# A change to a kernel

A Trainium2 kernel in raw Bass. Each change is traced through the code before it is run; then its result is given, and at the end why.

## The inputs

From the reference program:

~~~python
D_MODEL = 1024
BATCH = 1
SEQ = 512
DEPTH = 1
GRID_W = 64
CTX_LEN = 256
EPS = 1e-6
N_MOD = 6
SGU_WIDTH = 1024
SGU_CHUNK = 128
SGU_GROUPS = 8
SGU_GROUP_DIM = SGU_WIDTH // SGU_GROUPS
GLA_HEADS = 4
GLA_KEY_DIM = D_MODEL // 2
GLA_VAL_DIM = D_MODEL
GLA_HEAD_K = GLA_KEY_DIM // GLA_HEADS
GLA_HEAD_V = GLA_VAL_DIM // GLA_HEADS
GLA_RANK = 16
GLA_GATE_NORMALIZER = 16.0
GLA_CHUNK = 64
D_FF = 2816
CONV_K = 3
IN_SPLITS = (SGU_WIDTH, SGU_WIDTH, GLA_KEY_DIM, GLA_VAL_DIM, D_MODEL, D_MODEL, GLA_KEY_DIM, GLA_VAL_DIM, 2 * GLA_RANK)
D_IN = sum(IN_SPLITS)
OFF_KVG = sum(IN_SPLITS[:6])
HY_WIDTH = 512
HY_GROUPS = 8
HY_ORDER = 2
HY_EMB = 33
HY_BANDS = (HY_EMB - 1) // 2
HY_FILT_HIDDEN = 64
HY_FAST_DECAY = 0.3
HY_SLOW_DECAY = 1.5
HY_DECAY_TARGET = 1e-2
HY_MAX_DECAY = math.log(HY_DECAY_TARGET) / HY_FAST_DECAY
HY_MIN_DECAY = math.log(HY_DECAY_TARGET) / HY_SLOW_DECAY
HY_COLS = 3 * HY_WIDTH
RW_WIDTH = 512
RW_HEAD = 64
RW_HEADS = RW_WIDTH // RW_HEAD
def setup_inputs(seed=0):
    out = dict(first_inputs(seed))
    for name, value in second_inputs(seed + 1).items():
        if name != "x":
            out[name + "_2"] = value
    return out
def setup_inputs(seed=0):
    import zlib
    import numpy as np
    out = dict(_drawn_inputs(seed))
    spreads = {}
    factors = {'ctx': 3.727,
     'c_ctx': 5.653,
     'b_ada': 4.603,
     'sgu_ln_g': 8.0,
     'sgu_ln_b': 64.0,
     'sgu_b': 4.295,
     'gla_b2': 8.0,
     'gla_norm_g': 4.638,
     'ffn_conv_b': 8.0,
     'hy_conv_b_2': 8.0,
     'hy_filt_b1_2': 3.051,
     'hy_filt_b2_2': 3.416,
     'hy_filt_b3_2': 2.886,
     'hy_sin_freq_2': 8.0,
     'rw_w2_2': 5.973,
     'rw_a0_2': 7.964,
     'rw_a2_2': 2.73,
     'rw_k_k_2': 26.127,
     'rw_k_a_2': 4.957,
     'rw_gn_w_2': 8.0,
     'rw_gn_b_2': 28.816,
     'ln1_b_2': 2.793,
     'ln2_b_2': 2.881}
    for name, (base, spread) in spreads.items():
        noise = np.random.default_rng([zlib.crc32(name.encode()), seed]).standard_normal(out[name].shape)
        drawn = base * np.exp(spread * noise) if base else spread * noise
        out[name] = __import__('jax').numpy.asarray(drawn.astype(out[name].dtype))
    for name, factor in factors.items():
        out[name] = (out[name] * factor).astype(out[name].dtype)
    return out
~~~

## The kernel

This version passes the check below. Parts that the changes do not touch are left out, as marked.

~~~python
import math
from contextlib import ExitStack
import numpy as np
import concourse.bass as bass
from concourse import mybir
F32 = mybir.dt.float32
ACT = mybir.ActivationFunctionType
ALU = mybir.AluOpType
P = 128
D = 1024
L = 512
LC = 256
DT = D // P
TT = L // P
TC = LC // P
HEADS = 4
DK, DV = 128, 256
# ... lines 18 to 20 left out
FT = FF // P
# ... lines 22 to 26 left out
BLK = 256
# ... lines 28 to 47 left out
STREAM = [
    ("ada1", ADA_FIRST), ("lr", 1), ("k", 2), ("q", 2), ("v", 4), ("ada2", ADA_REST), ("r", 4), ("gb", 4),
# ... lines 50 to 52 left out
BLOCK_ORDER, _rest = [], [("ada2", _i) for _i in range(ADA_REST)]
for _name, _n in STREAM:
    for _i in range(0 if _name == "ada2" else _n):
# ... lines 56 to 70 left out
class Progress:
# ... lines 72 to 75 left out
    def stage(self, nc, ctx, name):
        self.signals[name] = Signal(self, name, ctx.enter_context(nc.semaphore(name)))
        return self.signals[name]
    def after(self, *what):
        name, count = self.known[what] if self.known is not None else (next(iter(self.signals)), 1)
        return self.signals[name].sem, count
class Signal:
    def __init__(self, progress, name, sem):
        self.progress, self.name, self.sem, self.count = progress, name, sem, 0
    def did(self, *what):
        self.count += 1
        if what:
            self.note(what)
        return self.sem, 1
    def both(self, *whats):
        self.count += 1
        for what in whats:
            self.note(what)
        return self.sem, 1
    def note(self, what):
        found = self.progress.found
        assert what not in found or what[0] in ("y", "rexp"), what
        found[what] = (self.name, self.count)
    def loaded(self, *what):
        self.count += 16
        self.progress.found[what] = (self.name, self.count)
        return self.sem, 16
# ... lines 103 to 108 left out
def _build(nc, io, progress, ctx):
    after = progress.after
# ... lines 111 to 135 left out
    mod = small[:, 16:80]
# ... lines 137 to 142 left out
    stats_x = small[:, 184:184 + 96].rearrange("p (d h c s) -> p d h c s", d=2, h=4, c=4)
    stats_c = small[:, 280:280 + 48].rearrange("p (d h c s) -> p d h c s", d=2, h=4, c=2)
# ... lines 145 to 153 left out
    ada_sums = [small[:, 512 + BLK * i:512 + BLK * (i + 1)] for i in range(2)]
    job_stats = small[:, 1024:1048].rearrange("p (b c s) -> p b c s", b=2, c=4)
    psum_full = progress.stage(nc, ctx, "psum_full")
# ... lines 157 to 167 left out
    hT = tiles(1, DT)
    ctxT = tiles(2, DT, LC, 0)
    hcT = tiles(2, DT, LC, 2048)
    sq, sqc = hT, hcT
    rstd = tiles(4, 2)
    kT, kcT = tiles(4, HEADS), tiles(4, HEADS, LC, 2048)
    lrT, lrcT = at(4, L, 3072)[0:33], at(4, LC, 3584)[0:33]
    v_tok = tiles(5, TT, D)
    vc_tok = tiles(6, TC, D)
    qT = tiles(6, HEADS, L, 2048)
# ... lines 178 to 181 left out
    q_dec = [tiles(8, HEADS, L, 2048 * d) for d in range(2)]
    k_inv = [tiles(9, HEADS, L, 2048 * d) for d in range(2)]
    kc_inv = [tiles(3, HEADS, LC, 2048 + 1024 * d) for d in range(2)]
    k_tok = [tiles(2, TT, L, 2048 * d) for d in range(2)]
    kc_tok = [tiles(3, TC, L, 1024 * d) for d in range(2)]
    s_gla = [at(6, DV, 2048 + 256 * i) for i in range(8)]
    sm = [[[at(7 if d == 0 else 4, DV, 256 * (4 * h + c)) for c in range(TT)] for h in range(HEADS)]
# ... lines 189 to 205 left out
    work = [scratch[:, L * i:L * (i + 1)] for i in range(2)]
# ... lines 207 to 224 left out
    for s in range(2):
        base = 7168 * s
        sets.append(dict(
# ... lines 228 to 232 left out
            k_tok=at(3, 512, base + 6656).rearrange("p (c f) -> p c f", c=4)))
# ... lines 234 to 265 left out
    order = [(0, 1, 2, 3), (3, 2, 1, 0)]
    JOBS = [(hp, d) for hp in range(HT) for d in range(2)]
    LO, HI = slice(0, 64), slice(64, 128)
    def bank(*name):
        return banks[:, bank_of[name], :]
    @block.tensor
    def _(pe):
        taken = [0]
        def take(*name):
            b = taken[0] % BANKS
            taken[0] += 1
            if b in bank_user:
                pe.wait_ge(*after(*("free",) + bank_user[b]))
            bank_user[b] = name
            bank_of[name] = b
            return banks[:, b, :]
        def weights(name, i):
            n = POSITION[name, i]
            pe.wait_ge(*after("block", n))
            return ring[:, n % RING, :].rearrange("p (k c) -> p k c", c=BLK)
        def weights_done(name, i, *group):
            block_done[POSITION[name, i]] = ("psum",) + group
        def linear(name, b, rhs, rhs_ready, group, tiles_of=(0, 1), kt=DT):
            w = weights(name, b)
            for j in tiles_of:
                t = 2 * b + j
                ps = take(group, t)
                for k in range(kt):
                    pe.wait_ge(*after(rhs_ready, k))
                    mm = pe.matmul(ps, w[:, k, j * P:(j + 1) * P], rhs[:, k, :], start=k == 0, stop=k == kt - 1)
                mm.then_inc(*psum_full.did("psum", group, t))
            weights_done(name, b, group, t)
        def feature_sum(group, src, ready, weight, n=L, kt=DT):
            pe.wait_ge(*after("consts"))
            ps = take(group)
            for k in range(kt):
                pe.wait_ge(*after(ready, k))
                mm = pe.matmul(ps[:, 0:n], weight, src[:, k, :], start=k == 0, stop=k == kt - 1)
# ... lines 304 to 352 left out
        def later_modulation():
            b = ada2_next[0]
            ada2_next[0] += 1
            if 0 <= b - 1 < ADA_REST:
                modulation("ada2", b - 1, [ada_sums])
        def token_major(group, w, b, src, half):
            ps = take(group, b, half)
            for i in range(2):
                tt = 2 * half + i
                for k in range(DT):
                    mm = pe.matmul(ps[:, i * BLK:(i + 1) * BLK], src[:, k, tt * P:(tt + 1) * P], w[:, k, :],
                                   start=k == 0, stop=k == DT - 1)
            mm.then_inc(*psum_full.did("psum", group, b, half))
        def keys(b):
            w = weights("k", b)
            for j in range(2):
                t = 2 * b + j
                for group, src, n in (("kc", hcT, LC), ("k", hT, L)):
# ... lines 371 to 375 left out
            weights_done("k", b, "k", t)
            later_modulation()
        def values(b):
            w = weights("v", b)
            token_major("vc", w, b, hcT, 0)
            token_major("v", w, b, hT, 0)
            token_major("v", w, b, hT, 1)
            weights_done("v", b, "v", b, 1)
            later_modulation()
# ... lines 385 to 389 left out
        def cumulate(group, log_decay, ready, d, cps):
            for h in range(HEADS):
                for cp in range(cps):
                    ps = take(group, d, h, cp)
                    for i in range(2):
                        c = 2 * cp + i
                        pe.wait_ge(*after(ready, d, c))
                        mm = pe.matmul(ps[:, i * CUM:(i + 1) * CUM], log_decay[d][:, c, h * P:(h + 1) * P],
                                       gla_cum[d], start=True, stop=True)
                    mm.then_inc(*psum_full.did("psum", group, d, h, cp))
        def key_tokens(group, src, ready, chunks):
            for d in range(2):
                for c in range(chunks):
                    ps = take(group, d, c)
                    for h in range(HEADS):
                        pe.wait_ge(*after(ready, d, h, c // 2))
                        mm = pe.transpose(ps[:, h * P:(h + 1) * P], src[d][:, h, c * P:(c + 1) * P], ident)
                    mm.then_inc(*psum_full.did("psum", group, d, c))
        def scores(c):
            for d in range(2):
                ps = take("sc", d, c)
                for h in range(HEADS):
                    pe.wait_ge(*after("k_inv", d, h, c // 2))
# ... lines 413 to 418 stand in the diff
            for k in range(DT):
                pe.wait_ge(*after(ready, k))
                mm = pe.matmul(ps[0:32, 0:n], w[:, k, 0:32], src[:, k, :], start=k == 0, stop=k == DT - 1)
            mm.then_inc(*psum_full.did("psum", group))
        weights_done("lr", 0, "lr")
        later_modulation()
        keys(0)
        pe.wait_ge(*after("gla_w2"))
        pe.wait_ge(*after("lrcT"))
        pe.wait_ge(*after("lrT"))
        pe.wait_ge(*after("lr_ones"))
        gates("zc", 0, lrcT, TC)
        gates("zc", 1, lrcT, TC)
        keys(1)
        gates("z", 0, lrT, TT)
        linear("q", 0, hT, "hT", "q")
        later_modulation()
        gates("z", 1, lrT, TT)
        linear("q", 1, hT, "hT", "q")
        later_modulation()
        for d in range(2):
            cumulate("cumc", lac, "lac", d, 1)
        values(0)
        cumulate("cum", la, "la", 0, 2)
        values(1)
        cumulate("cum", la, "la", 1, 2)
# ... lines 445 to 472 stand in the diff
                pe.wait_ge(*after("osq", 2 * h + vt))
                mm = pe.matmul(ps, ones, osq[:, (2 * h + vt) % 4, :], start=vt == 0, stop=vt == 1)
            mm.then_inc(*psum_full.did("psum", "oss", h))
        for h in range(HEADS):
            for vt in range(2):
                ps = take("o", 2 * h + vt)
                vcols = slice(h * DV + vt * P, h * DV + (vt + 1) * P)
                for c in range(TT):
                    pe.wait_ge(*after("sc", c))
                    pe.wait_ge(*after("sm", 0, h, c))
                    pe.wait_ge(*after("sm", 1, h, c))
                    out = ps[:, c * P:(c + 1) * P]
                    pe.matmul(out, v_tok[:, c, vcols], sc[:, c, h * P:(h + 1) * P], start=True, stop=False)
                    for d in range(2):
                        mm = pe.matmul(out, sm[d][h][c][:, vt * P:(vt + 1) * P], q_dec[d][:, h, c * P:(c + 1) * P],
# ... lines 488 to 491 left out
        for b in range(4):
            linear("r", b, hT, "hT", "r")
            later_modulation()
            if b == 0:
                out_sum(HEADS - 1)
        for b in range(4):
            linear("gb", b, hT, "hT", "gb")
            later_modulation()
        for b in range(4):
            linear("br_b", b, oT, "ob", "br_b")
        for b in range(4):
            linear("ga", b, hT, "hT", "ga")
        for b in range(4):
            w = weights("vs", b)
            token_major("vs", w, b, hT, 0)
            token_major("vs", w, b, hT, 1)
            weights_done("vs", b, "vs", b, 1)
        for b in range(4):
            linear("u", b, hT, "hT", "u")
# ... lines 511 to 527 left out
        for b in range(FT // 2):
            for group, base in (("fa", 0), ("fv", 1)):
                w = weights("up", 2 * b + base)
                for j in range(2):
                    ps = take(group, 2 * b + j)
                    for k in range(DT):
                        pe.wait_ge(*after("h2T", k))
                        mm = pe.matmul(ps, w[:, k, j * P:(j + 1) * P], hT[:, k, :], start=k == 0, stop=k == DT - 1)
                    mm.then_inc(*psum_full.did("psum", group, 2 * b + j))
                weights_done("up", 2 * b + base, group, 2 * b + 1)
        def down(name, group, src, ready):
            for b in range(4):
                ps = [take(group, 2 * b + j) for j in range(2)]
                for part in range(3):
                    w = weights(name, 3 * b + part)
                    kt = min(8, FT - 8 * part)
                    for j in range(2):
                        for k in range(kt):
                            pe.wait_ge(*after(ready, 8 * part + k))
                            mm = pe.matmul(ps[j], w[:, k, j * P:(j + 1) * P], src[:, 8 * part + k, :],
                                           start=part == 0 and k == 0, stop=part == 2 and k == kt - 1)
                        if part == 2:
                            mm.then_inc(*psum_full.did("psum", group, 2 * b + j))
                    if part < 2:
                        mm.then_inc(*psum_full.did("psum", group, "part", b, part))
                        weights_done(name, 3 * b + part, group, "part", b, part)
                weights_done(name, 3 * b + 2, group, 2 * b + 1)
# ... lines 555 to 562 left out
        def rwkv_projection(i):
            b = RW_ORDER[i]
            w = weights("rw_in", i)
# ... lines 566 to 576 left out
            weights_done("rw_in", i, "rw", last)
# ... lines 578 to 677 left out
        def chain_u(j, step):
            hp, d = JOBS[j]
            s = sets[j % 2]
            c = order[d][step]
# ... lines 682 to 691 left out
        def chain_sa(j, step):
            s = sets[j % 2]
            c = order[JOBS[j][1]][step]
# ... lines 695 to 700 left out
        def chain_out(j, step):
            hp, d = JOBS[j]
            s = sets[j % 2]
            c = order[d][step]
            pe.wait_ge(*after("sa", j, step))
            if step < 3:
                ps = take("ch", j, step)
                for h in range(2):
                    rows = (LO, HI)[h]
                    pe.matmul(ps[rows, 0:64], s["b_tok"][:, c, rows], sab[:, h, :], start=True, stop=False)
                    mm = pe.matmul(ps[rows, 0:64], s["k_tok"][:, c, rows],
# ... lines 712 to 775 left out
        for hp in range(HT):
# ... lines 777 to 779 left out
        for hp in range(HT):
# ... lines 781 to 784 left out
        for hp in range(HT):
# ... lines 786 to 798 left out
        for o in range(2):
            z, ready = xv_tok, (lambda k: ("xv_tok", k)) if o == 0 else (lambda k: ("z2", k))
            for ft in range(TT):
                for cs in range(2):
                    ps = take("Z", o, cs, ft)
                    for k in range(TT):
                        pe.wait_ge(*after(*ready(k)))
# ... lines 806 to 821 left out
        def half_width(name, group, src, ready):
            for b in range(2):
# ... lines 824 to 826 left out
                for j in range(4):
                    ps = take(group, 4 * b + j)
                    for k in range(HT):
                        pe.wait_ge(*after(ready, k))
                        mm = pe.matmul(ps, w[:, k, j * P:(j + 1) * P], src[:, k, :], start=k == 0, stop=k == HT - 1)
                    mm.then_inc(*psum_full.did("psum", group, 4 * b + j))
                weights_done(name, b, group, 4 * b + j)
# ... lines 834 to 839 left out
        for b in range(FT // 2):
            for group, base in (("fg", 0), ("fu", 1)):
                w = weights("up2", 2 * b + base)
# ... lines 843 to 848 left out
                weights_done("up2", 2 * b + base, group, 2 * b + 1)
# ... lines 850 to 853 left out
    def _(dve):
        V = nc.vector
        def mul(out, a, b):
            return V.tensor_tensor(out, a, b, ALU.mult)
        def stt(out, a, scalar, b, op0, op1):
            return V.scalar_tensor_tensor(out, a, scalar, b, op0, op1)
# ... lines 860 to 863 left out
        now = dve_in["start"]
# ... lines 865 to 876 left out
        def sine_argument(n):
            dve.wait_ge(now.sem, now.count)
            dve.wait_ge(*after("filt_a", n))
            V.tensor_scalar(filt_k, filt_a, 1.0 / turn, magic, ALU.mult, ALU.add).then_inc(*now.did("fk", n))
            dve.wait_ge(*after("fk", n))
            V.tensor_scalar(filt_k, filt_k, -magic, None, ALU.add).then_inc(*now.did("fr", n, -1))
            dve.wait_ge(*after("fr", n, -1))
            for i, part in enumerate(parts):
                stt(filt_a, filt_k, -part, filt_a, ALU.mult, ALU.add).then_inc(*now.did("fr", n, i))
                dve.wait_ge(*after("fr", n, i))
            V.tensor_scalar(filt_a, filt_a, 3.1415925, -3.1415925, ALU.min, ALU.max).then_inc(*now.did("filt_r", n))
        def filters(o):
            for sd in range(2):
                for tt in range(TT):
# ... lines 891 to 894 left out
                    if (sd, tt) == (0, 0):
# ... lines 896 to 898 left out
                        V.tensor_tensor(first, first, skip_row[:, o * HW:(o + 1) * HW], ALU.add).then_inc(
# ... lines 900 to 903 left out
        def modulation_sums(name, b, vectors):
            n = POSITION[name, b]
            w = ring[:, n % RING, :].rearrange("p (k c) -> p k c", c=BLK)
            dve.wait_ge(*after("block", n))
            dve.wait_ge(*after("csil"))
            for k in range(DT):
                for i, sums in enumerate(vectors):
                    out = sums[b % 2]
                    if k:
                        dve.wait_ge(*after(name + "_part", b, i, k - 1))
                        stt(out, w[:, k, :], csil[:, k, i:i + 1], out, ALU.mult, ALU.add).then_inc(
                            *now.did(*(name + "_sums", b, i) if k == DT - 1 else (name + "_part", b, i, k)))
                    else:
                        V.tensor_scalar(out, w[:, k, :], csil[:, k, i:i + 1], None, ALU.mult).then_inc(
                            *now.did(name + "_part", b, i, k))
            block_done[n] = (name + "_sums", b, len(vectors) - 1)
        def modulation_columns(name, b, outs, first):
            dve.wait_ge(*after("psum", name, b))
            t = 2 * b
            for i, (out, what) in enumerate(outs):
                V.tensor_tensor(out[:, first + t:first + t + 2], bank(name, b)[:, 2 * i:2 * i + 2],
                                cols[:, COL["b_ada"] + first + t:COL["b_ada"] + first + t + 2], ALU.add).then_inc(
                    *now.both((what, b), *([("free", name, b)] if i == len(outs) - 1 else [])))
        sine_argument(0)
        dve.wait_ge(*after("filters_out"))
        for o in range(2):
            V.tensor_tensor(fsd[:, o, 0, :], fw4[:, o, 0, :], fw4[:, o, 1, :], ALU.add).then_inc(
# ... lines 931 to 936 left out
        modulation_sums("ada1", 0, ada1_sums)
        modulation_sums("ada1", 1, ada1_sums)
        modulation_columns("ada1", 0, ((mod, "mod"), (modc, "modc")), 0)
        filters(1)
        dve.wait_ge(now.sem, now.count)
        V.memset(lrcT[32:33, :], 1.0).then_inc(*now.did())
        V.memset(lrT[32:33, :], 1.0).then_inc(*now.did("lr_ones"))
        for b in range(2, ADA_FIRST):
            if b > 2:
                modulation_columns("ada1", b - 2, ((mod, "mod"), (modc, "modc")), 0)
            modulation_sums("ada1", b, ada1_sums)
# ... lines 948 to 950 left out
        for b in (ADA_FIRST - 2, ADA_FIRST - 1):
            modulation_columns("ada1", b, ((mod, "mod"), (modc, "modc")), 0)
        g1 = cols[:, COL["norm1_g"]:COL["norm1_g"] + 8]
        dve.wait_ge(*after("modc", ADA_FIRST - 1))
        stt(gs1c, modc[:, 8:16], 1.0, g1, ALU.add, ALU.mult).then_inc(*now.did("gs1c"))
        stt(gs1, mod[:, 8:16], 1.0, g1, ALU.add, ALU.mult).then_inc(*now.did("gs1"))
# ... lines 957 to 959 left out
        for k in range(DT):
            stt(hcT[:, k, :], ctxT[:, k, :], gs1c[:, k:k + 1], rstd[:, 1, 0:LC], ALU.mult, ALU.mult).then_inc(
# ... lines 962 to 965 left out
        for k in range(DT):
            stt(hT[:, k, :], xT[:, k, :], gs1[:, k:k + 1], rstd[:, 0, :], ALU.mult, ALU.mult).then_inc(
                *now.did("hT_scaled", k))
        def later_modulation(b):
            modulation_sums("ada2", b, [ada_sums])
            if b:
                modulation_columns("ada2", b - 1, ((mod, "mod2"),), 16)
        now = dve_in["gla"]
        def log_sigmoid(group, out, d, chunks, first):
            for tt in range(chunks):
                dve.wait_ge(*after("soft", group, d, tt))
                stt(out[d][:, tt, :], bank(group, d, tt), 0.0, soft[(first + tt) % 8], ALU.min, ALU.subtract).then_inc(
                    *now.both(("la" if group == "z" else "lac", d, tt), ("free", group, d, tt)))
        exp_count = [0]
        def decayed(group, d, cps):
            inc = slice(1, P + 1) if d == 0 else slice(0, P)
            for h in range(HEADS):
                for cp in range(cps):
                    e = exp_count[0]
                    exp_count[0] += 1
                    plus, minus = exps[:, e % 2], exps[:, 2 + e % 2]
                    dve.wait_ge(*after("exp", group, d, h, cp))
                    st = stats_c if group == "cumc" else stats_x
                    V.tensor_copy(st[:, d, h, 2 * cp:2 * cp + 2, :], plus[:, :, P + 1:CUM]).then_inc(
                        *now.did("stats", group, d, h, cp))
                    span = slice(2 * cp * P, 2 * (cp + 1) * P)
                    src, dst = (kcT, kc_inv) if group == "cumc" else (kT, k_inv)
                    dve.wait_ge(*after("kcT" if group == "cumc" else "kT", h))
                    if group == "cum":
                        dve.wait_ge(*after("qT", h))
                        mul(q_dec[d][:, h, span].rearrange("p (c t) -> p c t", c=2),
                            qT[:, h, span].rearrange("p (c t) -> p c t", c=2), plus[:, :, inc]).then_inc(
                            *now.did("q_dec", d, h, cp))
# ... lines 999 to 1004 stand in the diff
                dve.wait_ge(*after("psum", "sc", d, c))
                V.tensor_scalar(work[0], bank("sc", d, c), BIG, -BIG, ALU.min, ALU.max).then_inc(
                    *now.both(("clamped", d, c), ("free", "sc", d, c)))
                dve.wait_ge(*after("clamped", d, c))
                out = sc[:, c, :] if d == 0 else work[1]
                mul(out.rearrange("p (h t) -> p h t", h=4), work[0].rearrange("p (h t) -> p h t", h=4),
                    incl[d].unsqueeze(1).to_broadcast([P, 4, P])).then_inc(*now.did("masked", d, c))
                dve.wait_ge(*after("masked", d, c))
            V.tensor_tensor(sc[:, c, :], sc[:, c, :], work[1], ALU.add).then_inc(*now.did("sc", c))
            dve.wait_ge(*after("sc", c))
        later_modulation(0)
        later_modulation(1)
        log_sigmoid("zc", lac, 0, TC, 0)
        log_sigmoid("zc", lac, 1, TC, 2)
        later_modulation(2)
        log_sigmoid("z", la, 0, TT, 4)
        later_modulation(3)
        log_sigmoid("z", la, 1, TT, 8)
        later_modulation(4)
        for d in range(2):
            decayed("cumc", d, 1)
        later_modulation(5)
        decayed("cum", 0, 2)
        later_modulation(6)
        decayed("cum", 1, 2)
# ... lines 1030 to 1065 stand in the diff
            V.reciprocal(r, r).then_inc(*now.did("o_rstd", h))
            dve.wait_ge(*after("o_rstd", h))
            for vt in range(2):
                t = 2 * h + vt
                dve.wait_ge(*after("oT", t))
                stt(oT[:, t, :], oT[:, t, :], col("gla_norm_g", t), r, ALU.mult, ALU.mult).then_inc(
                    *now.did("o_normed", t))
        now = dve_in["mix"]
        for t in range(DT):
            dve.wait_ge(*after("silu_r", t))
            dve.wait_ge(*after("o_normed", t))
            mul(oT[:, t, :], oT[:, t, :], silu_r[:, t, :]).then_inc(*now.did("ob", t))
            if t % 2 and t >= 1:
                later_modulation(9 + t // 2)
        for b in range(13, ADA_REST):
            later_modulation(b)
        modulation_columns("ada2", ADA_REST - 1, ((mod, "mod2"),), 16)
        dve.wait_ge(*after("mod2", ADA_REST - 1))
        stt(gs2, mod[:, 32:40], 1.0, cols[:, COL["norm2_g"]:COL["norm2_g"] + 8], ALU.add, ALU.mult).then_inc(
# ... lines 1085 to 1102 left out
        for n in range(TT):
# ... lines 1104 to 1108 left out
            V.tensor_tensor(vs_tok[:, n, :], vs_tok[:, n, :], ln_b, ALU.add).then_inc(*now.did("vn", n))
# ... lines 1110 to 1113 left out
        for t in range(DT):
# ... lines 1115 to 1119 left out
            V.tensor_tensor(sga[:, t, :], sga[:, t, :], sgb[:, t, :], ALU.add).then_inc(*now.did("merged", t))
        for t in range(DT):
            dve.wait_ge(*after("psum", "w_o", t))
            dve.wait_ge(*after("mod2", ADA_REST - 1))
            stt(xT[:, t, :], bank("w_o", t), mod[:, 16 + t:17 + t], xT[:, t, :], ALU.mult, ALU.add).then_inc(
                *now.both(("x1", t), ("free", "w_o", t)))
        now = dve_in["ffn"]
# ... lines 1127 to 1131 left out
        for k in range(DT):
            stt(hT[:, k, :], xT[:, k, :], gs2[:, k:k + 1], rstd2[:, 0, :], ALU.mult, ALU.mult).then_inc(
                *now.did("h2T_scaled", k))
        for t in range(FT):
            a = acc[:, t % 4, :].rearrange("p (y x) -> p y x", x=GRID)
            dve.wait_ge(*after("conv", t, 0))
            for tap in range(1, 9):
                ky, kx = tap // 3, tap % 3
                stt(a, pads[:, t % 4, ky:ky + ROWS, kx:kx + GRID], col("conv_w", tap * FT + t), a, ALU.mult,
                    ALU.add).then_inc(*now.did("conv", t, tap))
# ... lines 1142 to 1145 left out
        for t in range(DT):
            dve.wait_ge(*after("psum", "down", t))
            stt(xT[:, t, :], bank("down", t), mod[:, 40 + t:41 + t], xT[:, t, :], ALU.mult, ALU.add).then_inc(
# ... lines 1149 to 1152 left out
        for k in range(DT):
            stt(x2T[:, k, :], xT[:, k, :], col("final_norm_g", k), rstd2[:, 1, :], ALU.mult, ALU.mult).then_inc(
                *now.did("x2T", k))
        now = dve_in["rwkv"]
        dve.wait_ge(dve_in["ffn"].sem, dve_in["ffn"].count)
# ... lines 1158 to 1160 left out
        V.tensor_scalar(mix_one, mu, -1.0, 1.0, ALU.mult, ALU.add).then_inc(*now.did("mix_one"))
        V.tensor_scalar(half_ka, ka, 0.5, None, ALU.mult).then_inc(*now.did())
        V.tensor_scalar(rest_ka, ka, -0.5, 1.0, ALU.mult, ALU.add).then_inc(*now.did())
# ... lines 1164 to 1175 left out
        def keys_normalised(hp):
# ... lines 1177 to 1182 left out
            stt(nkkT[:, hp, :], nkkT[:, hp, :], -1.0, n, ALU.mult, ALU.mult).then_inc(*now.did("nkk", hp))
        def mix(i):
            t = RW_TILES[i]
            dve.wait_ge(*after("raw", t))
            V.tensor_tensor(pair_sum[:, i % 2, :], raw[:, i % 3, 0:L], raw[:, i % 3, 2:L + 2], ALU.add).then_inc(
# ... lines 1188 to 1190 left out
            stt(mixed[t], pair_sum[:, i % 2, :], mix_half[:, t:t + 1], mixed[t], ALU.mult, ALU.add).then_inc(
# ... lines 1192 to 1205 left out
        def prepare(j, part):
# ... lines 1207 to 1211 left out
            dve.wait_ge(now.sem, now.count)
            if part == 0:
                dve.wait_ge(*after("a", j))
                V.tensor_scalar(job_t, aT, half_ka[:, hp:hp + 1], rest_ka[:, hp:hp + 1], ALU.mult, ALU.add).then_inc(
# ... lines 1216 to 1218 left out
            if part == 1:
                V.tensor_scalar(job_t, aT, -0.5, -0.5, ALU.mult, ALU.add).then_inc(*now.did("job_t2", j))
# ... lines 1221 to 1224 left out
                else:
                    V.tensor_tensor(kd_sum, kd_sum, kdT, ALU.add).then_inc(*now.did("kd_sum2", hp))
            if part == 2:
# ... lines 1228 to 1230 left out
                if d == 1:
                    stt(kd_sum, kd_sum, col("r_k", hp), rT[:, hp, :], ALU.mult, ALU.mult).then_inc(
# ... lines 1233 to 1246 left out
        def inverse_start(j):
# ... lines 1248 to 1250 left out
            V.tensor_tensor(lt, lt, ident.unsqueeze(1).to_broadcast([P, 8, P]), ALU.add).then_inc(*now.did("lt", j))
# ... lines 1252 to 1260 left out
        def invert_y(j, lv, half):
            dve.wait_ge(*after("psum", "iy", j, lv, half))
            dve.wait_ge(now.sem, now.count)
# ... lines 1264 to 1266 left out
        def chain_start(j, step):
            if step:
                c = order[JOBS[j][1]][step]
# ... lines 1270 to 1274 left out
        def chain_sa(j, step):
            dve.wait_ge(now.sem, now.count)
# ... lines 1277 to 1279 left out
        def chain_end(j, step):
            hp, d = JOBS[j]
            c = order[d][step]
            dve.wait_ge(now.sem, now.count)
            if step < 3:
                dve.wait_ge(*after("psum", "ch", j, step))
                st = job_stats[:, j % 2, c, :]
                s = state[:, j % 2, :]
                if step == 0:
                    V.tensor_scalar(s, bank("ch", j, step)[:, 0:64], st[:, 2:3], None, ALU.mult).then_inc(
                        *now.both(("state", j, 1), ("free", "ch", j, step)))
                else:
                    V.tensor_scalar(state_t, bank("ch", j, step)[:, 0:64], st[:, 2:3], None, ALU.mult).then_inc(
                        *now.both(("state_t", j, step), ("free", "ch", j, step)))
                    dve.wait_ge(*after("state_t", j, step))
                    stt(s, s, st[:, 1:2], state_t, ALU.mult, ALU.add).then_inc(*now.did("state", j, step + 1))
# ... lines 1296 to 1299 left out
            else:
                dve.wait_ge(*after("y_chunk", j - 1, c))
                ins = V.tensor_tensor(y, bank("cy", j, step)[:, 0:P], y, ALU.add)
# ... lines 1303 to 1347 left out
        dve.wait_ge(now.sem, now.count)
        for hp in range(HT):
            dve.wait_ge(*after("psum", "ym", hp))
            dve.wait_ge(*after("y", 2 * hp + 1))
            stt(yT[:, hp, :], bank("ym", hp), -1.0 / RH, yT[:, hp, :], ALU.mult, ALU.add).then_inc(
# ... lines 1353 to 1355 left out
        for hp in range(HT):
# ... lines 1357 to 1360 left out
            stt(yT[:, hp, :], yT[:, hp, :], col("gn_w", hp), r, ALU.mult, ALU.mult).then_inc(*now.did("yn", hp))
            dve.wait_ge(*after("yn", hp))
            dve.wait_ge(*after("bonus", hp))
            stt(yT[:, hp, :], yT[:, hp, :], col("gn_b", hp), rvT[:, hp, :], ALU.add, ALU.add).then_inc(
# ... lines 1365 to 1368 left out
        now = dve_in["hyena"]
        dve.wait_ge(dve_in["rwkv"].sem, dve_in["rwkv"].count)
        V.memset(raw_h[:, :, 0:1], 0.0).then_inc(*now.did())
        V.memset(raw_h[:, :, L + 1:L + 2], 0.0).then_inc(*now.did("raw_zero2"))
        for t in range(12):
            dve.wait_ge(*after("hy0", t))
            stt(hyT[:, t, :], raw_h[:, t % 3, 0:L], col("hy_conv_w", t), hyT[:, t, :], ALU.mult, ALU.add).then_inc(
                *now.did("hy1", t))
            dve.wait_ge(*after("hy1", t))
            stt(hyT[:, t, :], raw_h[:, t % 3, 2:L + 2], col("hy_conv_w", 24 + t), hyT[:, t, :], ALU.mult,
                ALU.add).then_inc(*now.did("hyT", t))
        for o in range(2):
            Hc, Hs = Hcs[o]
            for ft in range(TT):
                p = [prod[:, 4 * (ft % 2) + i, :] for i in range(4)]
                dve.wait_ge(now.sem, now.count)
# ... lines 1385 to 1396 left out
                V.tensor_tensor(Ycs[1][:, ft, :], p[2], p[3], ALU.add).then_inc(*now.did("Y", o, 1, ft))
            for tt in range(TT):
# ... lines 1399 to 1404 left out
                stt(out, bank("conv", o, tt), 1.0 / L, gate, ALU.mult, ALU.mult).then_inc(
                    *now.both(name, ("free", "conv", o, tt)))
        now = dve_in["ffn2"]
        dve.wait_ge(dve_in["hyena"].sem, dve_in["hyena"].count)
# ... lines 1409 to 1412 left out
        for t in range(DT):
# ... lines 1414 to 1418 left out
            V.tensor_tensor(gate_h[:, t, :], gate_h[:, t, :], gate_r[:, t, :], ALU.add).then_inc(
                *now.did("merged2", t))
        for n, group in enumerate(("w_o2", "down2")):
            for t in range(DT):
                dve.wait_ge(*after("psum", group, t))
                stt(x2T[:, t, :], x2T[:, t, :], ALPHA, bank(group, t), ALU.mult, ALU.add).then_inc(
                    *now.both(("res%d" % n, t), ("free", group, t)))
            dve.wait_ge(now.sem, now.count)
# ... lines 1427 to 1437 left out
            for t in range(DT):
                stt(lnc[:, t, :], lnc[:, t, :], col("ln%d_w" % (n + 1), t), r, ALU.mult, ALU.mult).then_inc(
# ... lines 1440 to 1447 left out
    def _(act):
# ... lines 1449 to 1452 left out
        now = act_in["start"]
# ... lines 1454 to 1485 left out
        for g in range(4):
# ... lines 1487 to 1489 left out
            for ft in range(TT):
                act.wait_ge(*after("psum", "H", g // 2, g % 2, ft))
                run(half[:, ft, :], bank("H", g // 2, g % 2, ft), ACT.Copy).then_inc(
# ... lines 1493 to 1495 left out
        for k in range(DT):
            act.wait_ge(*after("hcT_scaled", k))
            run(hcT[:, k, :], hcT[:, k, :], ACT.Identity, bias=modc[:, k:k + 1]).then_inc(*now.did("hcT", k))
        for k in range(DT):
            act.wait_ge(*after("hT_scaled", k))
            run(hT[:, k, :], hT[:, k, :], ACT.Identity, bias=mod[:, k:k + 1]).then_inc(*now.did("hT", k))
        now = act_in["gla"]
        def keys(b):
            for t in (2 * b, 2 * b + 1):
                act.wait_ge(*after("psum", "kc", t))
                run(kcT[:, t, :], bank("kc", t)[:, 0:LC], ACT.Copy).then_inc(*now.both(("kcT", t), ("free", "kc", t)))
                act.wait_ge(*after("psum", "k", t))
                run(kT[:, t, :], bank("k", t), ACT.Copy).then_inc(*now.both(("kT", t), ("free", "k", t)))
        def queries(b):
            for t in (2 * b, 2 * b + 1):
                act.wait_ge(*after("psum", "q", t))
                run(qT[:, t, :], bank("q", t), ACT.Copy, scale=DK ** -0.5).then_inc(
                    *now.both(("qT", t), ("free", "q", t)))
        def evacuate_tokens(group, b, half, dst, func, name):
            act.wait_ge(*after("psum", group, b, half))
            run(dst[:, 2 * half:2 * half + 2, b * BLK:(b + 1) * BLK],
                bank(group, b, half).rearrange("p (i c) -> p i c", i=2), func).then_inc(
                *now.both(name, ("free", group, b, half)))
        def values(b):
            evacuate_tokens("vc", b, 0, vc_tok, ACT.Copy, ("vc_tok", b))
            evacuate_tokens("v", b, 0, v_tok, ACT.Copy, ("v_tok0", b))
            evacuate_tokens("v", b, 1, v_tok, ACT.Copy, ("v_tok", b))
# ... lines 1523 to 1537 left out
        def exponentials(group, d, cps):
            inc = slice(1, P + 1) if d == 0 else slice(0, P)
            for h in range(HEADS):
# ... lines 1541 to 1550 left out
        def key_tokens(group, dst, chunks, name):
            for d in range(2):
                for c in range(chunks):
                    act.wait_ge(*after("psum", group, d, c))
                    run(dst[d][:, c, :], bank(group, d, c), ACT.Copy).then_inc(
                        *now.both((name, d, c), ("free", group, d, c)))
        act.wait_ge(*after("psum", "lrc"))
        act.wait_ge(*after("lr_ones"))
        run(lrcT[0:32, :], bank("lrc")[0:32, 0:LC], ACT.Copy).then_inc(*now.both(("lrcT",), ("free", "lrc")))
        act.wait_ge(*after("psum", "lr"))
        run(lrT[0:32, :], bank("lr")[0:32, :], ACT.Copy).then_inc(*now.both(("lrT",), ("free", "lr")))
        keys(0)
        act.wait_ge(*after("spectrum_stored", 2))
        act.wait_ge(*after("spectrum_stored", 3))
        log_sigmoid(0)
        keys(1)
        log_sigmoid(4)
        queries(0)
        log_sigmoid(8)
        queries(1)
        for d in range(2):
            exponentials("cumc", d, 1)
        values(0)
        exponentials("cum", 0, 2)
        values(1)
# ... lines 1576 to 1591 stand in the diff
                act.wait_ge(*after("o_normed", 2 * (h - 2) + 1))
            run(work[h % 2], bank("oss", h), ACT.Sqrt, scale=1.0 / DV, bias=eps(0)).then_inc(
                *now.both(("o_rms", h), ("free", "oss", h)))
        for h in range(HEADS):
            for t in (2 * h, 2 * h + 1):
                act.wait_ge(*after("psum", "o", t))
                run(oT[:, t, :], bank("o", t), ACT.Copy).then_inc(*now.did("oT", t))
                if h >= 2:
                    act.wait_ge(*after("psum", "oss", h - 2))
                run(osq[:, t % 4, :], bank("o", t), ACT.Square).then_inc(*now.both(("osq", t), ("free", "o", t)))
            if h >= 1:
                output_rms(h - 1)
        now = act_in["mix"]
        def evacuate(group, t, dst, func, name, **kw):
            act.wait_ge(*after("psum", group, t))
            run(dst, bank(group, t), func, **kw).then_inc(*now.both((name, t), ("free", group, t)))
        for t in range(DT):
            evacuate("r", t, silu_r[:, t, :], ACT.Silu, "silu_r")
            if t == 1:
                output_rms(HEADS - 1)
# ... lines 1612 to 1615 left out
        for b in range(4):
            for half in range(2):
                evacuate_tokens("vs", b, half, vs_tok, ACT.Gelu, ("vs", b, half))
# ... lines 1619 to 1629 left out
        now = act_in["ffn"]
        for k in range(DT):
            act.wait_ge(*after("h2T_scaled", k))
            run(hT[:, k, :], hT[:, k, :], ACT.Identity, bias=mod[:, 24 + k:25 + k]).then_inc(*now.did("h2T", k))
# ... lines 1634 to 1637 left out
        for t in range(FT):
# ... lines 1639 to 1641 left out
            run(pads[:, t % 4, 1:1 + ROWS, 1:1 + GRID], bank("fa", t).rearrange("p (y x) -> p y x", x=GRID),
                ACT.Copy).then_inc(*now.both(("pad", t), ("free", "fa", t)))
# ... lines 1644 to 1657 left out
        now = act_in["rwkv"]
# ... lines 1659 to 1664 left out
        def project(i):
# ... lines 1666 to 1668 left out
            evacuate("rw", t, raw[:, i % 3, 1:L + 1], ACT.Copy, "raw")
            act.wait_ge(*after("raw", t))
            run(mixed[t], raw[:, i % 3, 1:L + 1], ACT.Copy, scale=mix_one[:, t:t + 1]).then_inc(
# ... lines 1672 to 1701 left out
        def tokens(j):
            for i, dst in ((0, "b_tok"), (1, "k_tok")):
                act.wait_ge(*after("psum", "tok", j, i))
                run(sets[j % 2][dst], bank("tok", j, i).rearrange("p (c f) -> p c f", c=4), ACT.Copy).then_inc(
                    *now.both(("tok", j, i), ("free", "tok", j, i)))
        def inverse_start(j, half):
            act.wait_ge(*after("psum", "x0", j, half))
            run(X[:, 4 * half:4 * half + 4, :], bank("x0", j, half).rearrange("p (s t) -> p s t", s=4),
                ACT.Copy).then_inc(*now.both(("x", j, 0, half), ("free", "x0", j, half)))
        def invert_xg(j, lv, half):
            for what, dst, name in (("ix", X, "x"), ("ig", sets[j % 2]["g"], "g")):
                act.wait_ge(*after("psum", what, j, lv, half))
                run(dst[:, 4 * half:4 * half + 4, :], bank(what, j, lv, half).rearrange("p (s t) -> p s t", s=4),
                    ACT.Copy).then_inc(*now.both((name, j, lv + 1, half), ("free", what, j, lv, half)))
        def chain_u(j, step):
            act.wait_ge(*after("psum", "cu", j, step))
            run(ub, bank("cu", j, step)[:, 0:P].rearrange("p (h v) -> p h v", h=2), ACT.Copy).then_inc(
# ... lines 1719 to 1721 left out
        for c in range(TT):
            evacuate("vt", c, rv_tok[:, c, :], ACT.Copy, "rv_tok")
# ... lines 1724 to 1743 left out
        for hp in range(HT):
# ... lines 1745 to 1749 left out
        now = act_in["hyena"]
        act.wait_ge(*after("raw_zero2"))
        for t in range(12):
            if t >= 3:
                act.wait_ge(*after("hyT", t - 3))
            evacuate("hy", t, raw_h[:, t % 3, 1:L + 1], ACT.Copy, "hraw")
# ... lines 1756 to 1758 left out
        for c in range(TT):
            evacuate("hvt", c, xv_tok[:, c, :], ACT.Copy, "xv_tok")
        for c in range(TT):
            evacuate("hxt", c, x1_tok[:, c, :], ACT.Copy, "x1_tok")
        now = act_in["ffn2"]
# ... lines 1764 to 1782 left out
    def _(pool):
# ... lines 1784 to 1789 left out
        pool.wait_ge(*after("psum", "kt", 1, 3))
# ... lines 1791 to 1813 left out
    def _(sp):
# ... lines 1815 to 1817 left out
        for n in range(NBLOCKS):
# ... lines 1819 to 1822 left out
            sp.dma_start(ring[:, n % RING, :], io["weights"][n]).then_inc(*slot_loaded[n % RING].loaded("block", n))
# ... lines 1824 to 1866 left out
def _blocks(w, width=BLK):
    k, n = w.shape
    kt = 2048 // width
    rows, colsn = -(-k // (kt * P)) * kt * P, -(-n // width) * width
# ... lines 1871 to 1874 left out
    w = w.reshape(rows // (kt * P), kt, P, colsn // width, width)
    return w.transpose(3, 0, 2, 1, 4).reshape(-1, P, kt * width)
def kernel(**inputs):
# ... lines 1878 to 1886 left out
    streams = {
        "ada1": _blocks(m["w_ada"][:, :2048]), "ada2": _blocks(m["w_ada"][:, 2048:]),
# ... lines 1889 to 1898 left out
    weights = np.stack([streams[name][i] for name, i in BLOCK_ORDER])
# ... lines 1900 to 1923 left out
    arrays = {
        "weights": weights, "cols": table.T, "consts": consts,
# ... lines 1926 to 1945 left out
~~~

## The check

Each version is built for the chip and then run in the instruction-level simulator with its race detector on. The run must end, and the outputs must be finite and agree with the reference within bounds. A version can fail by a data race, a semaphore race, a deadlock, NaN or inf, wrong values, a read of memory that it has not written, or a refusal by the build. The simulator fills memory that was never written with NaN and refuses most reads of bytes that still belong to an earlier tile.

## Change 1, to the kernel above

~~~diff
--- before.py
+++ after.py
@@ -413,6 +413,24 @@
                     mm = pe.matmul(ps[:, h * P:(h + 1) * P], k_inv[d][:, h, c * P:(c + 1) * P],
                                    q_dec[d][:, h, c * P:(c + 1) * P], start=True, stop=True)
                 mm.then_inc(*psum_full.did("psum", "sc", d, c))
+        def added(step, hp):
+            for d in range(2):
+                if step < 2:
+                    c = (step, 1 - step)[d]
+                    keys, vals = kc_tok[d], vc_tok
+                    pe.wait_ge(*after("kc_tok", d, c))
+                    pe.wait_ge(*after("vc_tok", 2 * hp + 1))
+                else:
+                    c = order[d][step - 2]
+                    keys, vals = k_tok[d], v_tok
+                    pe.wait_ge(*after("k_tok", d, c))
+                    pe.wait_ge(*after("v_tok", 2 * hp + 1))
+                ps = take("su", step, d, hp)
+                for i in range(2):
+                    h = 2 * hp + i
+                    mm = pe.matmul(ps[:, i * DV:(i + 1) * DV], keys[:, c, h * P:(h + 1) * P],
+                                   vals[:, c, h * DV:(h + 1) * DV], start=True, stop=True)
+                mm.then_inc(*psum_full.did("psum", "su", step, d, hp))
         w = weights("lr", 0)
         for group, src, ready, n in (("lrc", hcT, "hcT", LC), ("lr", hT, "hT", L)):
             ps = take(group)
@@ -445,28 +463,25 @@
         values(2)
         key_tokens("ktc", kc_inv, "kc_inv", TC)
         scores(0)
+        w = weights("v", 3)
+        token_major("vc", w, 3, hcT, 0)
+        key_tokens("kt", k_inv, "k_inv", TT)
         scores(1)
-        values(3)
+        for step in range(2):
+            added(step, 0)
+            added(step, 1)
+        token_major("v", w, 3, hT, 0)
+        added(2, 0)
+        added(3, 0)
         scores(2)
+        token_major("v", w, 3, hT, 1)
+        weights_done("v", 3, "v", 3, 1)
+        later_modulation()
+        added(4, 0)
+        added(2, 1)
         scores(3)
-        key_tokens("kt", k_inv, "k_inv", TT)
-        for step in range(5):
-            for d in range(2):
-                if step < 2:
-                    c, keys, vals, ready = (step, 1 - step)[d], kc_tok[d], vc_tok, ("kc_tok", d, (step, 1 - step)[d])
-                else:
-                    c = order[d][step - 2]
-                    keys, vals, ready = k_tok[d], v_tok, ("k_tok", d, c)
-                pe.wait_ge(*after(*ready))
-                for hp in range(2):
-                    ps = take("su", step, d, hp)
-                    for i in range(2):
-                        h = 2 * hp + i
-                        for b in range(4):
-                            pe.wait_ge(*after(*(("vc_tok", b) if step < 2 else ("v_tok", b))))
-                        mm = pe.matmul(ps[:, i * DV:(i + 1) * DV], keys[:, c, h * P:(h + 1) * P],
-                                       vals[:, c, h * DV:(h + 1) * DV], start=True, stop=True)
-                    mm.then_inc(*psum_full.did("psum", "su", step, d, hp))
+        added(3, 1)
+        added(4, 1)
         def out_sum(h):
             ps = take("oss", h)
             for vt in range(2):
@@ -999,6 +1014,32 @@
                     mul(dst[d][:, h, span].rearrange("p (c t) -> p c t", c=2),
                         src[:, h, span].rearrange("p (c t) -> p c t", c=2), minus[:, :, 0:P]).then_inc(
                         *now.both(("kc_inv" if group == "cumc" else "k_inv", d, h, cp), ("exp_used", e)))
+        def states(step, hp):
+            for d in range(2):
+                if step < 2:
+                    c, st, group = (step, 1 - step)[d], stats_c, "cumc"
+                else:
+                    c, st, group = order[d][step - 2], stats_x, "cum"
+                dve.wait_ge(*after("psum", "su", step, d, hp))
+                ps = bank("su", step, d, hp)
+                for i in range(2):
+                    h = 2 * hp + i
+                    s = s_gla[4 * d + h]
+                    add = ps[:, i * DV:(i + 1) * DV]
+                    freed = [("free", "su", step, d, hp)] if i else []
+                    dve.wait_ge(*after("stats", group, d, h, c // 2))
+                    if step == 0:
+                        V.tensor_scalar(s, add, st[:, d, h, c, 2:3], None, ALU.mult).then_inc(
+                            *now.both(("s", step, d, h), *freed))
+                    else:
+                        if step >= 2:
+                            dve.wait_ge(*after("sm", d, h, order[d][step - 2]))
+                        t = work[0][:, i * DV:(i + 1) * DV]
+                        dve.wait_ge(now.sem, now.count)
+                        V.tensor_scalar(t, add, st[:, d, h, c, 2:3], None, ALU.mult).then_inc(
+                            *now.both(("s_add", step, d, h), *freed))
+                        dve.wait_ge(*after("s_add", step, d, h))
+                        stt(s, s, st[:, d, h, c, 1:2], t, ALU.mult, ALU.add).then_inc(*now.did("s", step, d, h))
         def scores(c):
             for d in range(2):
                 dve.wait_ge(now.sem, now.count)
@@ -1030,36 +1071,19 @@
         later_modulation(7)
         scores(0)
         scores(1)
-        later_modulation(8)
+        for step in range(2):
+            states(step, 0)
+            states(step, 1)
+        states(2, 0)
+        states(3, 0)
         scores(2)
+        states(4, 0)
+        states(2, 1)
         scores(3)
-        for step in range(5):
-            for d in range(2):
-                if step < 2:
-                    c, st, group = (step, 1 - step)[d], stats_c, "cumc"
-                else:
-                    c, st, group = order[d][step - 2], stats_x, "cum"
-                for hp in range(2):
-                    dve.wait_ge(*after("psum", "su", step, d, hp))
-                    ps = bank("su", step, d, hp)
-                    for i in range(2):
-                        h = 2 * hp + i
-                        s = s_gla[4 * d + h]
-                        add = ps[:, i * DV:(i + 1) * DV]
-                        freed = [("free", "su", step, d, hp)] if i else []
-                        dve.wait_ge(*after("stats", group, d, h, c // 2))
-                        if step == 0:
-                            V.tensor_scalar(s, add, st[:, d, h, c, 2:3], None, ALU.mult).then_inc(
-                                *now.both(("s", step, d, h), *freed))
-                        else:
-                            if step >= 2:
-                                dve.wait_ge(*after("sm", d, h, order[d][step - 2]))
-                            t = work[0][:, i * DV:(i + 1) * DV]
-                            dve.wait_ge(now.sem, now.count)
-                            V.tensor_scalar(t, add, st[:, d, h, c, 2:3], None, ALU.mult).then_inc(
-                                *now.both(("s_add", step, d, h), *freed))
-                            dve.wait_ge(*after("s_add", step, d, h))
-                            stt(s, s, st[:, d, h, c, 1:2], t, ALU.mult, ALU.add).then_inc(*now.did("s", step, d, h))
+        modulation_columns("ada2", 7, ((mod, "mod2"),), 16)
+        states(3, 1)
+        states(4, 1)
+        modulation_sums("ada2", 8, [ada_sums])
         for h in range(HEADS):
             dve.wait_ge(*after("o_rms", h))
             r = work[h % 2]
@@ -1576,16 +1600,24 @@
         exponentials("cum", 1, 2)
         values(2)
         key_tokens("ktc", kc_tok, TC, "kc_tok")
-        values(3)
+        evacuate_tokens("vc", 3, 0, vc_tok, ACT.Copy, ("vc_tok", 3))
         key_tokens("kt", k_tok, TT, "k_tok")
-        act.wait_ge(*after("k_inv", 1, 3, 1))
-        for i in range(TT):
+        def decayed_states(i, hp):
             for d in range(2):
                 c = order[d][i]
-                for h in range(HEADS):
+                for h in (2 * hp, 2 * hp + 1):
                     act.wait_ge(*after("s", 1 + i, d, h))
                     run(sm[d][h][c], s_gla[4 * d + h], ACT.Copy, scale=stats_x[:, d, h, c, 0:1]).then_inc(
                         *now.did("sm", d, h, c))
+        decayed_states(0, 0)
+        decayed_states(0, 1)
+        evacuate_tokens("v", 3, 0, v_tok, ACT.Copy, ("v_tok0", 3))
+        decayed_states(1, 0)
+        decayed_states(2, 0)
+        evacuate_tokens("v", 3, 1, v_tok, ACT.Copy, ("v_tok", 3))
+        decayed_states(3, 0)
+        for i in range(1, TT):
+            decayed_states(i, 1)
         def output_rms(h):
             act.wait_ge(*after("psum", "oss", h))
             if h >= 2:
~~~

### Trace

1. Hunks in order.
   - PE gains `added(step, hp)`: reads `kc_tok`/`k_tok` and `vc_tok`/`v_tok`, takes banks `("su", step, d, hp)`.
   - PE order: `values(3)` is split in three, `key_tokens("kt", ...)` moves from after `scores(3)` to before `scores(1)`, and `added` calls are interleaved.
   - DVE gains `states(step, hp)`, the old body.
   - DVE order: states are interleaved with scores, and `later_modulation(8)` is split into columns 7 and sums 8.
   - ACT order: vc 3 is evacuated before `kt`, `decayed_states` is interleaved with both v 3 halves, and the wait on `("k_inv", 1, 3, 1)` is removed.

2. Does `added` wait for enough of v? For hp=0, columns are h*256 with h=0,1, so 0..511, which are blocks 0 and 1. The wait is `after("v_tok", 1)`, the second half of block 1, counted after blocks 0 and 1 on one ACT semaphore. For hp=1, columns 512..1023 are covered by `("v_tok", 3)`, emitted with half 1 after half 0. `vc_tok` is alike. Each is enough.

3. What did the removed ACT wait protect? `sm[1]` sits in region 4 over `kT` and `kcT`, which DVE reads for `k_inv`. Each `sm` write still has `act.wait_ge(*after("s", 1 + i, d, h))`. "s" counts on the same DVE signal as `k_inv`, and `states` follows `decayed("cum", 1, 2)`, so the count is higher. `lrT` in region 4 is read by PE gates before any su matmul. The removed wait is implied.

4. Does `k_tok` overwrite `hcT`? `k_tok[1]` is region 2 offset 2048, exactly `hcT`. Its last matmul reader is `token_major("vc", w, 3, hcT, 0)`, issued before the `kt` transposes. ACT waits for `psum kt d c`, and matmuls complete in program order. Ordered.

5. Does `s_gla` overwrite `qT` too early? It covers region 6, 2048..4095. `states(0, 0)` follows `scores(1)`, whose last `dve.wait_ge(*after("sc", c))` passes every `q_dec` count. Safe.

6. Is `work[0]` shared safely? Steps 1 to 4 of `states` run `dve.wait_ge(now.sem, now.count)` before writing `t`. `scores` opens each d with the same wait. ACT writes `work[h % 2]` in `output_rms`, after `decayed_states(3, 1)`, whose last wait is s(4,1,3), the final stt of the last states call. Ordered.

7. Can the bank rotation deadlock? BANKS is unprinted; 8 is assumed. Numbering takes from `values(2)`:
   - 0-2 vc2/v2, 3 ada2 6, 4-7 ktc, 8-9 sc0, 10 vc3, 11-18 kt, 19-20 sc1.
   - 21-28 su steps 0 and 1, 29 v3.0, 30-31 su(2,0), 32-33 su(3,0), 34-35 sc2.
   - 36 v3.1, 37 ada2 7, 38-39 su(4,0), 40-41 su(2,1), 42-43 sc3, 44-47 su(3,1), su(4,1).

   First trips: take 11 needs ada2 6, freed in `later_modulation(7)`; take 16 needs sc0, freed by DVE `scores(0)`. Middle: take 29 needs su(0,0), freed in states(0,0). Take 37 needs v3.0, which ACT empties after `decayed_states(0, 1)`; that needs only s at step 1.
   Before take 40 PE waits for `v_tok` 3. ACT reaches it after `decayed_states(2, 0)`, which needs states(3,0), which needs sm from `decayed_states(1, 0)` and banks 32-33, already issued. Take 40 then needs bank 32, freed there too.
   Last: take 45 needs ada2 7, freed by columns 7 after `scores(3)`; sc3 is 42-43, so already issued. Take 47 needs su(4,0). DVE states(3,1) needs `decayed_states(1, 1)`, which follows (3,0), fed by states(4,0). No cycle. With 7 banks, take 44 would need ada2 7, also free by then.

8. Does splitting modulation hurt? PE reaches modulation 7 after v 3; sums 7 precede `scores(0)`. Sums 8 overwrite `ada_sums[0]`, last read by PE modulation 6, whose psum DVE awaited in columns 6. PE's modulation 8 comes after r 0. The ring order lines are left out; no PE weight past v 3 is needed before sums 8.

9. Which outside waits lean on a moved increment? Pool has `pool.wait_ge(*after("psum", "kt", 1, 3))`. In the old order kt(1,3) was the last read of `k_inv`: scores 0..3 came first, then the transposes. One count therefore meant that region 9 was dead, and regions 4 and 5 were not implied by it. In the new order kt(1,3) is take 18. After it come `scores(1)`, `scores(2)` and `scores(3)`, whose matmuls use `k_inv[d][:, h, c * P:(c + 1) * P]` and `q_dec`. `after` looks up the new, smaller count, so this wait alone would release Pool before six score groups have read region 9.

10. Could something else hold Pool back? The lines after this wait are left out, so its destination is unseen. The count no longer orders scores 1 to 3, nor the v 3 matmuls, before Pool's work. The signal's meaning fits one purpose, reusing bytes the transposes read last, and those bytes are `k_inv`. A wait on `sc` in the hidden lines would be redundant in the old order. Another buffer dead at `kt` time, such as the old `hcT`, is taken by `k_tok`, so it is a weak candidate.

11. Are operands and names legal? `added` uses the same matmul shapes, 512 fp32 columns in one bank. Every `found` key is produced once: v_tok0 3, v_tok 3, vc_tok 3, s, sm. `now` in `states` and `decayed_states` is the gla stage at call time. Nothing is refused here.

12. Weighing: deadlock, SBUF overlays on PE/DVE/ACT and PSUM reuse all close. The one open place is Pool's unchanged wait, whose count moved ahead of scores 1 to 3. If Pool writes into region 9, as the wait's placement suggests, and nothing else holds Pool back, its write is unordered with PE reads of `k_inv`, which the race detector would report before any value check. The forecast is a data race, with doubt left by the unseen destination.

Verdict before the run: it fails with a data race (chance of passing: 30 in 100).

### Result

The version passed the check.

## Why change 1 passed

A near version deadlocked:

~~~text
DeadlockException: Deadlock detected!
simulate(): machine quiescent with 25 timeline(s) still parked — deadlock:
  core 0 I-10462: parked on SemWait { wait: SyncWait { sync_type: semaphore, id: 100, ant_name: Some("psum_full"), wait_mode: sem_ge_imm, wait_value: Some(153), wait_reg: None }, receive_overhead_ns: 11 }
  core 0 I-1195: parked on SemWait { wait: SyncWait { sync_type: semaphore, id: 106, ant_name: Some("dve_gla"), wait_mode: sem_ge_imm, wait_value: Some(248), wait_reg: None }, receive_overhead_ns: 29 }
[cut]
~~~

From that version to this one:

~~~diff
--- before.py
+++ after.py
@@ -1081,7 +1081,8 @@
         states(2, 1)
         scores(3)
+        modulation_columns("ada2", 7, ((mod, "mod2"),), 16)
         states(3, 1)
         states(4, 1)
-        later_modulation(8)
+        modulation_sums("ada2", 8, [ada_sums])
         for h in range(HEADS):
             dve.wait_ge(*after("o_rms", h))
~~~

The easiest place to break is PSUM slot reuse around modulation 7. Counting `take` calls from `values(2)`, the ada2 7 group is take 37, su(3,1) is 44 and 45, and su(4,1) is 46 and 47. `BANKS` is not printed. With eight banks, take 45 (step 3, hp 1, d=1) reuses the bank of take 37 (with seven, take 44 would), and `pe.wait_ge(*after(*("free",) + bank_user[b]))` waits for `("free", "ada2", 7)`.

Here `modulation_columns("ada2", 7, ...)` stands before `states(3, 1)`. It needs only modulation 7's matmuls, already issued, so the bank comes free.

In the near version those columns ran inside `later_modulation(8)`, after `states(4, 1)`. DVE would wait in `states(3, 1)` for su(3,1) d=1 while PE waited for DVE's free.

The message fits. Counting DVE increments in the gla stage gives 239 after `states(4, 1)`, 247 after sums 8 and 248 at columns 7, exactly the `dve_gla` value waited for. The `psum_full` 153 wait is likely DVE's for that su group; the message does not name it. The deciding rule is the code's bank rotation plus in-order streams.

On a chip. No chip run of this version is shown, and a pass in the simulator leaves that open.

The trace in hindsight. Step 7 walked the takes correctly and closed the real risk: "Take 45 needs ada2 7, freed by columns 7 after `scores(3)`". Its numbers recount.

The forecast went wrong at steps 9 and 10. Step 9 rightly saw that kt(1,3) now precedes scores 1 to 3. Step 10 then claimed "The signal's meaning fits one purpose, reusing bytes the transposes read last, and those bytes are `k_inv`". That Pool writes region 9 was assumed, not read from a line, and step 12 built the verdict on it.

The printed lines give only `pool.wait_ge(*after("psum", "kt", 1, 3))`. They show no Pool write to region 9, while every printed overlay on PE, DVE and ACT closed. That supported a pass with a noted doubt, not a race. The clean run with the race detector shows no such conflict. Calling `hcT` "a weak candidate" was sound, since `k_tok[1]` takes its bytes; it did not make `k_inv` the only candidate left.

To carry over. When consumers and producers are reordered over a rotating set of PSUM banks, number the takes and check that each bank's freeing instruction stands, on its own engine, before any wait for the group that reuses that bank. On a semaphore that one engine's matmuls raise in order, like `psum_full`, a wait whose count moved earlier is a fault only if something behind it, such as a conflicting access or a semaphore update, relied on the later count, and a trace can claim that only from a line it has read.
